# A change to a kernel

A Trainium2 kernel in Tile. Each change is traced through the code before it is run; then its result is given, and at the end why.

## The inputs

From the reference program:

~~~python
D_MODEL = 1024
BATCH = 1
SEQ = 1024
DEPTH = 1
D_MIX = D_MODEL
ATT_HEADS = 8
ATT_KV_HEADS = 2
ATT_HEAD_DIM = D_MIX // 16
ATT_WIDTH = ATT_HEADS * ATT_HEAD_DIM
ATT_KV_WIDTH = ATT_KV_HEADS * ATT_HEAD_DIM
WINDOW = 128
MLSTM_HEADS = 4
MLSTM_WIDTH = D_MIX - ATT_WIDTH
MLSTM_HEAD_DIM = MLSTM_WIDTH // MLSTM_HEADS
MLSTM_CHUNK = 64
QK_CONV_WIDTH = 4
IN_COLS = ATT_WIDTH + 2 * ATT_KV_WIDTH + 4 * MLSTM_WIDTH + 2 * MLSTM_HEADS
X_HEADS = 4
X_HEAD_DIM = D_MODEL // X_HEADS
MEM_LEN = 256
D_FF = 2816
FFN_CONV_WIDTH = 3
RMS_EPS = 1e-6
NEG_BIG = -1e30
kernel_name = 'hybrid_swa_mlstm_convffn_block'
_drawn_inputs = setup_inputs
def setup_inputs(seed: int = 0) -> dict:
    key = jax.random.key(seed)
    ks = jax.random.split(key, 22)
    f32 = jnp.float32
    def nrm(k, shape, scale):
        return jax.random.normal(k, shape, f32) * scale
    def gain(k, shape):
        return 1.0 + 0.02 * jax.random.normal(k, shape, f32)
    L = DEPTH
    f_bias = jnp.linspace(3.0, 6.0, MLSTM_HEADS, dtype=f32)
    return {
        'x': nrm(ks[0], (BATCH, SEQ, D_MODEL), 1.0),
        'mem': nrm(ks[1], (BATCH, MEM_LEN, D_MODEL), 1.0),
        'norm_mix_g': gain(ks[2], (L, D_MODEL)),
        'w_in': nrm(ks[3], (L, D_MODEL, IN_COLS), D_MODEL ** -0.5),
        'b_gate_if': jnp.concatenate(
            [nrm(ks[4], (L, MLSTM_HEADS), 0.1),
             f_bias[None] + nrm(ks[5], (L, MLSTM_HEADS), 0.1)], axis=-1),
        'conv_qk_w': nrm(ks[6], (L, QK_CONV_WIDTH, 2 * MLSTM_WIDTH), QK_CONV_WIDTH ** -0.5),
        'conv_qk_b': nrm(ks[7], (L, 2 * MLSTM_WIDTH), 0.02),
        'attn_sinks': nrm(ks[8], (L, ATT_HEADS), 0.5),
        'w_out': nrm(ks[9], (L, D_MIX, D_MODEL), D_MIX ** -0.5),
        'norm_xattn_g': gain(ks[10], (L, D_MODEL)),
        'norm_mem_g': gain(ks[11], (L, D_MODEL)),
        'wq_x': nrm(ks[12], (L, D_MODEL, X_HEADS * X_HEAD_DIM), D_MODEL ** -0.5),
        'wkv_x': nrm(ks[13], (L, D_MODEL, 2 * X_HEADS * X_HEAD_DIM), D_MODEL ** -0.5),
        'wo_x': nrm(ks[14], (L, X_HEADS * X_HEAD_DIM, D_MODEL), D_MODEL ** -0.5),
        'norm_ffn_g': gain(ks[15], (L, D_MODEL)),
        'w_up': nrm(ks[16], (L, D_MODEL, 2 * D_FF), D_MODEL ** -0.5),
        'conv_ffn_w': nrm(ks[17], (L, FFN_CONV_WIDTH, D_FF), FFN_CONV_WIDTH ** -0.5),
        'conv_ffn_b': nrm(ks[18], (L, D_FF), 0.02),
        'w_down': nrm(ks[19], (L, D_FF, D_MODEL), D_FF ** -0.5),
        'norm_final_g': gain(ks[20], (D_MODEL,)),
    }
def setup_inputs(seed=0):
    import zlib
    import numpy as np
    out = dict(_drawn_inputs(seed))
    spreads = {}
    factors = {'norm_mix_g': 7.131,
     'conv_qk_b': 42.356,
     'attn_sinks': 39.88,
     'norm_xattn_g': 8.0,
     'norm_mem_g': 8.0,
     'norm_ffn_g': 10.735,
     'conv_ffn_b': 30.078,
     'norm_final_g': 25.684}
    for name, (base, spread) in spreads.items():
        noise = np.random.default_rng([zlib.crc32(name.encode()), seed]).standard_normal(out[name].shape)
        drawn = base * np.exp(spread * noise) if base else spread * noise
        out[name] = jnp.asarray(drawn.astype(out[name].dtype))
    for name, factor in factors.items():
        out[name] = (out[name] * factor).astype(out[name].dtype)
    return out
~~~

## The kernel

This version passes the check below. Parts that the changes do not touch are left out, as marked.

~~~python
from contextlib import ExitStack
import concourse.bass as bass
import concourse.tile as tile
from concourse import mybir
from concourse.masks import make_identity
from concourse._compat import with_exitstack
F32 = mybir.dt.float32
F32R = mybir.dt.float32r
AF = mybir.ActivationFunctionType
ALU = mybir.AluOpType
AX = mybir.AxisListType
PSUM = bass.MemoryType.PSUM
DRAM = bass.MemoryType.DRAM
P = 128
S = 1024
D = 1024
KT = D // P
NB = S // P
HALF = 512
NM = 256
FF = 2816
NFF = FF // P
EPS = 1e-6
AH = 8
HD = 64
MH = 4
MD = 128
XH = 4
SLOT = 1024
WSLOT = 1024
NK = NFF // 2
PIECE = {"A11": 0, "S3": 1, "A12": 2, "A22": 3, "S1": 4, "S2": 5, "S4": 6}
class Pinned:
    on = False
    def __init__(self, tc, eng):
        self.tc, self.eng, self.last = tc, eng, None
    def __getattr__(self, name):
        f = getattr(self.eng, name)
        def call(*a, **k):
            ins = f(*a, **k)
            if Pinned.on:
                self.tc.keep_in_program_order(ins)
                self.last = ins.ins
            return ins
        return call
# ... lines 46 to 51 left out
):
    nc = tc.nc
    V, A, G, T = [Pinned(tc, e) for e in (nc.vector, nc.scalar, nc.gpsimd, nc.tensor)]
    const = ctx.enter_context(tc.tile_pool(name="const", bufs=1))
    wpool = ctx.enter_context(tc.tile_pool(name="wpool", bufs=3))
    big = ctx.enter_context(tc.tile_pool(name="big", bufs=33, reuse_waits="tile"))
    scr = ctx.enter_context(tc.tile_pool(name="scr", bufs=1, space=DRAM))
    mm = ctx.enter_context(tc.tile_pool(name="mm", bufs=3, space=PSUM))
    sm = ctx.enter_context(tc.tile_pool(name="sm", bufs=5, space=PSUM))
    def slot(name, dt=F32, pool=None):
        return (pool or big).tile([P, SLOT], dt, tag="t", name=name)
    def full(name, dt=F32, pool=None):
        return slot(name, dt, pool)[:, :S]
    def ps_mm(name):
        return mm.tile([P, HALF], F32, tag="mm", name=name)
    def ps_sm(name):
        return sm.tile([P, HALF], F32, tag="sm", name=name)
    ident = const.tile([P, P], F32, name="ident")
    make_identity(nc, ident)
    ones = const.tile([P, P], F32, name="ones")
    V.memset(ones, 1.0)
    mhalf = const.tile([P, NB], F32, name="mhalf")
    V.memset(mhalf, -0.5)
    warm = const.tile([P, 1], F32, name="warm")
    A.activation(warm, ones[:, 0:1], AF.Square)
    vec = const.tile([P, 160], F32, name="vec")
    A.dma_start(vec, vectors)
    def col(i):
        return vec[:, i:i + 1]
    G_MIX, G_X, G_MEM, G_FFN, C_QK, B_QK, C_FF, B_FF = 0, 8, 16, 24, 32, 64, 72, 138
    bgate = const.tile([P, 8], F32, name="bgate")
    sink = const.tile([P, 8], F32, name="sink")
    nsink = const.tile([P, 8], F32, name="nsink")
    def small_vectors():
        nc.sync.dma_start(bgate, b_gate_if.partition_broadcast(P).rearrange("q o n -> q (o n)"))
        nc.sync.dma_start(sink, attn_sinks.partition_broadcast(P).rearrange("q o n -> q (o n)"))
    wi = [0]
    def load_w(views, width):
        wi[0] += 1
        raw = wpool.tile([P, WSLOT], F32, tag="raw", name=f"raw{wi[0]}")
        hi = wpool.tile([P, WSLOT], F32R, tag="ws", name=f"whi{wi[0]}", bufs=6)
        lo = wpool.tile([P, WSLOT], F32R, tag="ws", name=f"wlo{wi[0]}", bufs=6)
        for fn, src in views:
# ... lines 95 to 102 left out
    def w_cols(w, c0, n, k0=0, kn=KT):
        src = w[k0 * P:(k0 + kn) * P, c0:c0 + n].rearrange("(k p) c -> p k c", p=P)
        hi, lo = load_w([(lambda t: t.rearrange("p (k c) -> p k c", k=kn), src)], kn * n)
        return [t[:, :kn * n].rearrange("p (k c) -> p k c", k=kn) for t in (hi, lo)]
    def three(ps, whi, wlo, ahi, alo, first, last, wstat=True):
        if wstat:
            T.matmul(ps, lhsT=whi, rhs=ahi, start=first, stop=False)
            T.matmul(ps, lhsT=whi, rhs=alo, start=False, stop=False)
            return T.matmul(ps, lhsT=wlo, rhs=ahi, start=False, stop=last)
        else:
            T.matmul(ps, lhsT=ahi, rhs=whi, start=first, stop=False)
            T.matmul(ps, lhsT=ahi, rhs=wlo, start=False, stop=False)
            return T.matmul(ps, lhsT=alo, rhs=whi, start=False, stop=last)
    last = [None]
    def dense_T(w, act, name, n=S, order=None, mid=None):
# ... lines 118 to 129 left out
        return res
    def split_psum(ps, hi, lo, scale=None):
        if scale is None:
            A.copy(hi, ps)
            V.tensor_tensor(lo, ps, hi.bitcast(F32), op=ALU.subtract)
        else:
            A.activation(hi, ps, AF.Copy, scale=scale)
            V.scalar_tensor_tensor(lo, ps, scale, hi.bitcast(F32), op0=ALU.mult, op1=ALU.subtract)
    def split_full(src, name, eng=V):
        hi, lo = full(name + "h", F32R), full(name + "l", F32R)
        A.copy(hi, src)
        eng.tensor_tensor(lo, src, hi.bitcast(F32), op=ALU.subtract)
        return hi, lo
    def rstd_of(dst, src):
        G.tensor_scalar(dst, src, 1.0 / D, EPS, op0=ALU.mult, op1=ALU.add)
        n = dst.shape[1]
        G.tensor_tensor(dst, dst, mhalf[:, 0:1].broadcast_to([P, n]) if n > NB else mhalf[:, :n], op=ALU.pow)
    xT_d = xT.rearrange("(k p) t -> k p t", p=P)
    x1_d = scr.tile([KT, P, S], F32, name="x1_d")
    x2_d = scr.tile([S, D], F32, name="x2_d")
    pc_d = scr.tile([NFF // 2, 7, P, HALF], F32, name="pc_d")
    gate_d = scr.tile([8, S], F32, name="gate_d")
    r1 = const.tile([P, NB], F32, name="r1")
    hT = [(full(f"hh{k}", F32R), full(f"hl{k}", F32R)) for k in range(KT)]
    ssq = const.tile([P, NB], F32, name="ssq")
    xin = [[full(f"xin{hf}_{s}").rearrange("p (q t) -> p q t", q=2) for s in range(4)] for hf in range(2)]
    vraw = [full(f"vraw{s}")[:, :784].rearrange("p (k c) -> p k c", k=2) for s in range(4)]
    def load_x(hf, s):
        nc.sync.dma_start(xin[hf][s], xT_d[2 * s:2 * s + 2, :, hf * HALF:(hf + 1) * HALF].rearrange("k p t -> p k t"))
    Pinned.on = True
# ... lines 160 to 170 left out
    for _ in range(8):
# ... lines 172 to 174 left out
    def gained(hf, k):
        sl = slice(hf * HALF, (hf + 1) * HALF)
        split_psum(xin[hf][k // 2][:, k % 2, :], hT[k][0][:, sl], hT[k][1][:, sl], col(G_MIX + k))
    def squares(hf, s):
        src = xin[hf][s].rearrange("p q t -> p (q t)")
        if s == 0:
            A.activation(sqs[hf], src, AF.Square)
        else:
            t = wpool.tile([P, WSLOT], F32, tag="raw", name=f"sq1_{hf}_{s}")
            A.activation(t, src, AF.Square)
            V.tensor_tensor(sqs[hf], sqs[hf], t, op=ALU.add)
    def root_mean(hf):
        hs = slice(hf * 4, hf * 4 + 4)
        pr = ps_sm(f"pr1_{hf}")
        for i in range(4):
            for q in range(2):
                T.matmul(pr[:, i:i + 1], lhsT=sqs[hf][:, q * HALF + i * P:q * HALF + (i + 1) * P], rhs=ones[:, 0:1],
                         start=q == 0, stop=q == 1)
        V.tensor_copy(ssq[:, hs], pr[:, 0:4])
        rstd_of(r1[:, hs], ssq[:, hs])
    def root_rows(hf):
        dg = full(f"dg1_{hf}")[:, 0:HALF]
        pr = ps_sm(f"prbc{hf}")
        for i in range(4):
            sl = slice(i * P, (i + 1) * P)
            V.tensor_scalar(dg[:, sl], ident, r1[:, hf * 4 + i:hf * 4 + i + 1], None, op0=ALU.mult)
            T.matmul(pr[:, sl], lhsT=ones, rhs=dg[:, sl], start=True, stop=True)
        V.tensor_copy(rbc[:, hf * HALF:(hf + 1) * HALF], pr)
    vparts = []
    def first_weights(s):
        hi, lo = [full(f"v{q}{s}", F32R)[:, :784].rearrange("p (k c) -> p k c", k=2) for q in ("hi", "lo")]
        A.copy(hi, vraw[s])
        V.tensor_tensor(lo, vraw[s], hi.bitcast(F32), op=ALU.subtract)
        vparts.append((hi, lo))
    vs = full("vs").rearrange("p (i c) -> p i c", c=P)
    gat = const.tile([P, NB, 36], F32, name="gat")
# ... lines 211 to 213 left out
    va_last = const.tile([P, MH, 129], F32, name="va_last")
    G.memset(va_last[:, :, 128:129], 1.0)
    def value_tile(h):
        t = slot(f"va{h}")[:, :(NB - 1) * 129].rearrange("p (c d) -> p c d", c=NB - 1)
        G.memset(t[:, :, 128:129], 1.0)
        va[h] = [t[:, c, :] for c in range(NB - 1)] + [va_last[:, h, :]]
# ... lines 220 to 222 left out
    def first_values(hf, s):
        for k in (2 * s, 2 * s + 1):
            if k == KT - 1:
                root_mean(hf)
            whi, wlo = vparts[s]
            for i in range(4):
                if k == 0:
                    pvg[hf][i] = (ps_mm if hf == 0 and i < 3 else ps_sm)(f"pvg{hf}_{i}")
                sl = slice((hf * 4 + i) * P, (hf * 4 + i + 1) * P)
                three(pvg[hf][i][:, 0:392], whi[:, k % 2, :], wlo[:, k % 2, :], hT[k][0][:, sl], hT[k][1][:, sl],
                      k == 0, k == KT - 1, wstat=False)
    def keep_values(hf):
        for j, ps in enumerate(pvg[hf]):
            i = hf * 4 + j
            for h in (0, 1):
                A.activation(va[h][i][:, 0:128], ps[:, h * P:(h + 1) * P], AF.Copy, scale=r1[:, i:i + 1])
            V.tensor_scalar(vs[:, i, :], ps[:, 256:384], r1[:, i:i + 1], None, op0=ALU.mult)
            for q in range(2):
                V.scalar_tensor_tensor(gat[:, i, 32 * q:32 * q + 4], ps[:, 384 + 4 * q:388 + 4 * q], r1[:, i:i + 1],
                                       bgate[:, 4 * q:4 * q + 4], op0=ALU.mult, op1=ALU.add)
# ... lines 243 to 259 left out
    Pinned.on = False
# ... lines 261 to 263 left out
    cat = [None] * KT
    with ExitStack() as actx:
        ap = actx.enter_context(tc.tile_pool(name="ap", bufs=1, reuse_waits="tile"))
        fg = gat[:, :, 32:36]
        e = const.tile([P, NB, 4], F32, name="e")
        V.scalar_tensor_tensor(e, fg, -1.0, fg, op0=ALU.mult, op1=ALU.max)
        A.activation(e, e, AF.Exp, scale=-1.0)
        z = const.tile([P, NB, 4], F32, name="z")
        V.tensor_scalar(z, e, 2.0, None, op0=ALU.add)
        V.reciprocal(z, z)
        V.tensor_tensor(z, z, e, op=ALU.mult)
        z2 = const.tile([P, NB, 4], F32, name="z2")
        V.tensor_tensor(z2, z, z, op=ALU.mult)
        pl = const.tile([P, NB, 4], F32, name="pl")
# ... lines 278 to 280 left out
        V.scalar_tensor_tensor(pl, pl, 1.0, z, op0=ALU.add, op1=ALU.mult)
        V.tensor_scalar(fg, fg, 0.0, None, op0=ALU.min)
        V.scalar_tensor_tensor(fg, pl, -2.0, fg, op0=ALU.mult, op1=ALU.add)
        tok = const.tile([P, NB, 36], F32, name="tok")
        def gate_rows():
# ... lines 286 to 305 left out
            mprev = const.tile([4, NB], F32, name="mprev")
# ... lines 307 to 315 left out
        def gate_columns(both):
            pg = ps_sm("pgt")
            for i in range(NB):
                T.transpose(pg[:, i * 36:(i + 1) * 36], both[:, i * P:(i + 1) * P], ident[0:36, 0:36])
            V.tensor_copy(tok.rearrange("p c h -> p (c h)"), pg[:, 0:NB * 36])
        bias8 = ap.tile([P, AH, 2 * P], F32, name="bias8")
        dist = full("dist")[:, :2 * P]
        G.iota(dist, pattern=[[-1, 2 * P]], base=P, channel_multiplier=1,
               allow_small_or_imprecise_dtypes=True)
        for h in range(AH):
            V.tensor_scalar(bias8[:, h, :], dist, -8.0 * 2.0 ** -(h + 1), None, op0=ALU.mult)
        G.affine_select(bias8, bias8, pattern=[[0, AH], [-1, 2 * P]], compare_op=ALU.is_ge,
                        fill=-8e30, base=P, channel_multiplier=1)
        G.affine_select(bias8, bias8, pattern=[[0, AH], [1, 2 * P]], compare_op=ALU.is_ge,
                        fill=-8e30, base=-1, channel_multiplier=-1)
        inv = MD ** -0.5
        for h in range(MH):
# ... lines 333 to 379 left out
            W = abc.rearrange("p (c t) -> p c t", t=P)
# ... lines 381 to 388 left out
            C = None
            for hf in range(2):
# ... lines 391 to 395 left out
                sc = ap.tile([P, HALF], F32, tag="w2", name=f"sc{h}_{hf}", bufs=8)
# ... lines 397 to 402 left out
                kt = ap.tile([P, HALF], F32, tag="w2", name=f"kt{h}_{hf}", bufs=8)
# ... lines 404 to 408 left out
                for ci in range(4):
# ... lines 410 to 416 left out
                    if c < NB - 1:
                        pu = pn[:, 256:385]
                        T.matmul(pu, lhsT=kt[:, cs], rhs=va[h][c], start=True, stop=True)
                        Cn = ap.tile([P, 129], F32, tag="C", name=f"C{h}_{c}", bufs=3)
# ... lines 421 to 425 left out
                        C = Cn
                    dn = ap.tile([P, 1], F32, tag="dn", name=f"dn{h}_{c}", bufs=4)
# ... lines 428 to 431 left out
                    ho = ap.tile([P, P], F32, tag="ho", name=f"ho{h}_{c}", bufs=3)
# ... lines 433 to 437 left out
        for ps, h0, nn in dense_T(w_cols(win, 512, P), hT, "pk"):
# ... lines 439 to 447 left out
        held, pos = None, [None]
        for j in range(4):
# ... lines 450 to 454 left out
            for ps, h0, nn in dense_T(wq, hT, f"pq{j}"):
# ... lines 456 to 458 left out
                for g in range(2):
                    gs, os = slice(g * HD, (g + 1) * HD), slice((1 - g) * HD, (2 - g) * HD)
                    A.copy(qT[g][gs, sl], t[gs])
                    V.tensor_tensor(qT[g][os, sl], t[gs], qT[g][gs, sl].bitcast(F32), op=ALU.subtract)
            if j == 2:
                for c in (4, 5):
                    cat[c] = split_full(cat[c], f"c{c}", G if c in (4, 6) else V)
            if j < 3:
                cat[j] = full(f"cat{j}")
            else:
                for c in (6, 7, 0, 1):
                    cat[c] = split_full(cat[c], f"c{c}", G if c in (4, 6) else V)
                cat[j] = full("c3h", F32R), full("c3l", F32R)
            skj = sink.rearrange("p (g j) -> p j g", g=2)[:, j, :]
            nskj = nsink.rearrange("p (g j) -> p j g", g=2)[:, j, :]
            def scores(n0, j=j, qT=qT, skj=skj, nskj=nskj):
                lows = [0 if n else P for n in (n0, n0 + 1)]
                tag = f"{j}_{n0}"
                st = ap.tile([P, 24], F32, tag="st", name=f"st{tag}", bufs=4)
# ... lines 478 to 480 left out
                for g in range(2):
                    gs = slice(g * HD, (g + 1) * HD)
                    pss = ps_sm(f"ps{tag}_{g}").rearrange("p (b c) -> p b c", b=2)
                    sg_ = ap.tile([P, HALF], F32, tag="w2", name=f"sS{tag}_{g}", bufs=8)
# ... lines 485 to 506 left out
            def values(n0, got, j=j):
# ... lines 508 to 513 left out
                for g in range(2):
                    pt = ps_sm(f"pt{tag}_{g}").rearrange("p (b k c) -> p b k c", b=2, k=2)
                    pT = ap.tile([P, HALF], F32, tag="w2", name=f"pT{tag}_{g}", bufs=8)
# ... lines 517 to 551 left out
    ep = ectx.enter_context(tc.tile_pool(name="ep", bufs=6, reuse_waits="tile"))
# ... lines 553 to 555 left out
    for i in range(2):
# ... lines 557 to 559 left out
        rm = const.tile([P, 1], F32, name=f"rm{i}")
        A.activation(sq, t, AF.Square, accum_out=rm)
        rstd_of(rm, rm)
        A.activation(t, t, AF.Copy, scale=rm)
# ... lines 564 to 570 left out
    def split_gain(src, name, gain):
        hi, lo = full(name + "h", F32R), full(name + "l", F32R)
        for h0 in range(0, S, HALF):
            sl = slice(h0, h0 + HALF)
            split_psum(src[:, sl], hi[:, sl], lo[:, sl], gain)
        return hi, lo
    def residual_in(dram, ct, name, pool=None):
        t = full(name, pool=pool)
        nc.sync.dma_start(t, dram[ct])
        return t
    def square_sum(acc, src, first):
        if first:
            A.activation(acc, src, AF.Square)
        else:
            t = full("sqt")
            w = src.shape[1]
            A.activation(t[:, :w], src, AF.Square)
            V.tensor_tensor(acc, acc, t[:, :w], op=ALU.add)
    def rstd_cols(acc, name):
        pr = ps_sm(f"pr_{name}")
        for i in range(NB):
            T.matmul(pr[:, i:i + 1], lhsT=acc[:, i * P:(i + 1) * P], rhs=ones[:, 0:1], start=True, stop=True)
        r = const.tile([P, NB], F32, name=f"r_{name}")
        V.tensor_copy(r, pr[:, 0:NB])
        rstd_of(r, r)
        return r
# ... lines 597 to 602 left out
    for ct in range(KT):
# ... lines 604 to 613 left out
        for ps, h0, nn in dense_T(w, cs_, f"py{ct}", order=order):
# ... lines 615 to 623 left out
    for ct in range(KT):
        for ps, _, nn in dense_T(w_cols(wkv, ct * P, P), hmk, f"pkx{ct}", n=NM):
            split_psum(ps, kx[ct // 4][:, ct % 4, :], kx[2 + ct // 4][:, ct % 4, :])
    vx = [full(f"vx{q}", F32R) for q in range(4)]
    for hf in range(2):
# ... lines 629 to 639 left out
    rxs = const.tile([P, NB], F32, name="rxs")
    V.tensor_scalar(rxs, rx, 1.0 / 16.0, None, op0=ALU.mult)
    nrxs = const.tile([P, NB], F32, name="nrxs")
    V.tensor_scalar(nrxs, rx, -1.0 / 16.0, None, op0=ALU.mult)
    oT = []
    held, at = None, [None]
    with tc.tile_pool(name="xp", bufs=3, reuse_waits="tile") as xp:
        for h in range(XH):
# ... lines 648 to 660 left out
            def scores(i0, h=h, qx=qx):
                tag = f"x{h}_{i0}"
                pss = ps_sm(f"ps{tag}").rearrange("p (i m) -> p i m", i=2)
                st = xp.tile([P, 8], F32, tag="st", name=f"st{tag}", bufs=4)
                mx, nm, sums, rd = [st[:, 2 * q:2 * q + 2] for q in range(4)]
                sS = xp.tile([P, 2, NM], F32, tag="sS", name=f"sS{tag}", bufs=3)
# ... lines 667 to 716 left out
    cp = ctx.enter_context(tc.tile_pool(name="cp", bufs=8, reuse_waits="tile"))
    wup, wdn = w_up[0], w_down[0]
    def pair(name, pool=None):
        return full(name, pool=pool).rearrange("p (q t) -> p q t", q=2)
    def split_block(src, name):
        t = full(name, F32R)
        hi, lo = t[:, 0:HALF], t[:, HALF:S]
        A.copy(hi, src)
        V.tensor_tensor(lo, src, hi.bitcast(F32), op=ALU.subtract)
        return hi, lo
    hidden = []
    acts = {n: [None] * 4 for n in ("B11", "B21", "B22", "T1", "T2", "T3", "T4")}
    banks = [0]
    class Up:
        def __init__(self, f):
            self.f = f
            self.w, self.out = {}, {}
            if self.second is wpool:
                self.c1 = wpool.tile([P, WSLOT], F32, tag="raw", name=f"c1_{f}")
            else:
                self.c1 = full(f"c1_{f}", pool=self.second)
            self.load(self.c1, f * P)
        def load(self, t, c0):
            nc.sync.dma_start(t.rearrange("p (k c) -> p k c", k=KT),
                              wup[:, c0:c0 + P].rearrange("(k p) c -> p k c", p=P))
        def split(self, w, act):
            t = wpool.tile([P, WSLOT], F32R, tag="ws", name=f"w{self.f}_{act}", bufs=6)
            hi, lo = t[:, 0:HALF], t[:, HALF:S]
            A.copy(hi, w)
            (G if self.f < 4 else V).tensor_tensor(lo, w, hi.bitcast(F32), op=ALU.subtract)
            self.w[act] = hi, lo
        def product(self, act):
            banks[0] += 1
            ps = (ps_mm if banks[0] % 8 < 3 else ps_sm)(f"pu{self.f}_{act}")
            hi, lo = self.w[act]
            for k in range(4):
                ks = slice(k * P, (k + 1) * P)
                three(ps, hi[:, ks], lo[:, ks], acts[act][k][0], acts[act][k][1], k == 0, k == 3)
            return ps
        def split_first(self):
            self.split(self.c1[:, 0:HALF], "B11")
            self.split(self.c1[:, HALF:S], "B21")
        def load_second(self):
            if self.second is wpool:
                self.c2 = wpool.tile([P, WSLOT], F32, tag="raw", name=f"c2_{self.f}")
            else:
                self.c2 = full(f"c2_{self.f}", pool=self.second)
            self.load(self.c2, FF + self.f * P)
        def first(self, pool):
            self.space(pool)
            self.ps = self.product("B11")
            self.keep_first()
            self.ps = self.product("B21")
            self.add_second()
        def space(self, pool):
            self.u = full(f"fu{self.f}", pool=pool)
        def keep_first(self):
            A.copy(self.u[:, HALF:S], self.ps)
        def add_second(self):
            V.tensor_tensor(self.u[:, 0:HALF], self.ps, self.u[:, HALF:S], op=ALU.add)
        def sums(self, s12, s34):
            a11, a12 = self.c1[:, 0:HALF], self.c1[:, HALF:S]
            a21, a22 = self.c2[:, 0:HALF], self.c2[:, HALF:S]
            s1, s2, s3, s4 = s12[:, 0, :], s12[:, 1, :], s34[:, 0, :], s34[:, 1, :]
            V.tensor_tensor(s1, a21, a22, op=ALU.add)
            V.tensor_tensor(s2, s1, a11, op=ALU.subtract)
            V.tensor_tensor(s4, a12, s2, op=ALU.subtract)
            V.tensor_tensor(s3, a11, a21, op=ALU.subtract)
            self.s = {"T1": s1, "T2": s2, "B22": s4, "T3": s3, "T4": a22}
        def multiply(self, act):
            if act not in self.w:
                self.split(self.s[act], act)
            self.out[act] = self.product(act)
        def combine(self, act):
            ps = self.out[act]
            if act == "T2":
                self.c = pair(f"c{self.f}", big if self.f < 2 else cp)
            c21, c22 = [self.c[:, q, :] for q in range(2)]
            if act == "T2":
                V.tensor_tensor(c21, ps, self.u[:, HALF:S], op=ALU.add)
                V.tensor_tensor(c22, self.out["T1"], c21, op=ALU.add)
            if act == "B22":
                V.tensor_tensor(self.u[:, HALF:S], ps, c22, op=ALU.add)
            if act == "T3":
                V.tensor_tensor(c22, ps, c22, op=ALU.add)
                V.tensor_tensor(c21, ps, c21, op=ALU.add)
            if act == "T4":
                V.tensor_tensor(c21, ps, c21, op=ALU.add)
                if self.f < NFF - 1:
                    self.end()
        def end(self):
            f, u = self.f, self.u
            acc = full(f"fa{f}", pool=cp)
            A.activation(acc, u, AF.Identity, scale=col(C_FF + 2 * NFF + f), bias=col(B_FF + f))
            for d in (1, 2):
                V.scalar_tensor_tensor(acc[:, d:], u[:, :S - d], col(C_FF + (2 - d) * NFF + f), acc[:, d:],
                                       op0=ALU.mult, op1=ALU.add)
            A.activation(acc, acc, AF.Silu)
            (G if self.f < 4 else V).tensor_tensor(acc, acc, self.c.rearrange("p q t -> p (q t)"), op=ALU.mult)
            hidden.append(acc)
            if f % 2:
                self.hidden_sums(f // 2, *hidden[f - 1:f + 1])
        def hidden_sums(self, kp, a, b):
            queue = nc.sync if kp < NK - 1 else G
            a1, a2, b1, b2 = a[:, 0:HALF], a[:, HALF:S], b[:, 0:HALF], b[:, HALF:S]
            t = full(f"hs{kp}", pool=cp)
            s1, s2 = t[:, 0:HALF], t[:, HALF:S]
            def keep(q, n, src):
                queue.dma_start(pc_d[kp, q:q + n].rearrange("q p c -> p q c"), src.rearrange("p (q c) -> p q c", q=n))
            keep(PIECE["A12"], 2, b)
            V.tensor_tensor(s1, a2, b2, op=ALU.add)
            V.tensor_tensor(s2, s1, a1, op=ALU.subtract)
            keep(PIECE["S1"], 2, t)
            V.tensor_tensor(a2, a1, a2, op=ALU.subtract)
            keep(PIECE["A11"], 2, a)
            V.tensor_tensor(b1, b1, s2, op=ALU.subtract)
            keep(PIECE["S4"], 1, b1)
    ups = []
    xps = [[], []]
    rbs = []
    natural = None
    def normed(hf, k, q):
        t = xps[hf][k][:, q, :]
        V.scalar_tensor_tensor(t, t, col(G_FFN + k + 4 * q), rbs[hf], op0=ALU.mult, op1=ALU.mult)
        return t
    def rms_sums(hf, sqf):
        pr = ps_sm(f"prf{hf}")
        for i in range(4):
            T.matmul(pr[:, i:i + 1], lhsT=sqf[:, i * P:(i + 1) * P], rhs=ones[:, 0:1], start=True, stop=True)
        rf = const.tile([P, 4], F32, name=f"rf{hf}")
        V.tensor_copy(rf, pr[:, 0:4])
        rstd_of(rf, rf)
        return rf
    def rms_rows(hf, rf):
        dg = full(f"dgf{hf}")
        prb = ps_sm(f"prfb{hf}")
        for i in range(4):
            sl = slice(i * P, (i + 1) * P)
            V.tensor_scalar(dg[:, sl], ident, rf[:, i:i + 1], None, op0=ALU.mult)
            T.matmul(prb[:, sl], lhsT=ones, rhs=dg[:, sl], start=True, stop=True)
        rbs.append(dg[:, HALF:S])
        V.tensor_copy(rbs[hf], prb)
    for hf in range(2):
        sl = slice(hf * HALF, (hf + 1) * HALF)
        sqf = full(f"sqf{hf}")[:, :HALF]
        for k in range(4):
            xq = pair(f"x2_{hf}_{k}", cp)
            xps[hf].append(xq)
            nc.sync.dma_start(xq, x1_d.rearrange("(q k) p t -> k p q t", q=2)[k][:, :, sl])
            st = full(f"x2s{hf}_{k}").rearrange("p (q c) -> p q c", q=2)
            for q in range(2):
                ct = k + 4 * q
                whi, wlo = w_cols(wo_x[0], ct * P, P)
                last = hf == 1 and ct == KT - 1
                if last:
                    Pinned.on = True
                    for u in ups:
                        u.split_first()
                ps = ps_mm(f"pyx{hf}_{ct}")
                for kk in range(KT):
                    mmi = three(ps, whi[:, kk, :], wlo[:, kk, :], os_[kk][0][:, sl], os_[kk][1][:, sl],
# ... lines 878 to 881 left out
                if hf == 1 and ct == 0:
                    with tc.issue_after(mmi.ins):
                        rms_rows(0, rf)
                    for q_, n in ((0, "B11"), (1, "B21")):
                        for k_ in range(4):
                            acts[n][k_] = split_block(normed(0, k_, q_), f"{n}_{k_}")
                V.tensor_tensor(xq[:, q, :], ps, xq[:, q, :], op=ALU.add)
                square_sum(sqf, xq[:, q, :], ct == 0)
                if last:
                    ups[0].space(big)
                    ups[0].split(ups[0].s["T1"], "T1")
                    ups[0].ps = ups[0].product("B11")
                def natural(hf=hf, k=k, q=q, ct=ct, sl=sl, src=xq[:, q, :], dst=st[:, q, :]):
                    pt = ps_sm(f"ptn{hf}_{k}_{q}")
                    for i in range(4):
                        T.transpose(pt[:, i * P:(i + 1) * P], src[:, i * P:(i + 1) * P], ident)
                    A.copy(dst, pt)
                    nc.sync.dma_start(x2_d[sl, ct * P:(ct + 1) * P].rearrange("(i p) c -> p i c", p=P),
                                      dst.rearrange("p (i c) -> p i c", c=P))
                if last:
                    natural()
            if hf and k == 1:
                Up.second = big
                for f in range(2):
                    ups.append(Up(f))
                    ups[f].load_second()
                    ups[f].sums(pair(f"s{f}_0"), pair(f"s{f}_1"))
                Up.second = wpool
        rf = rms_sums(hf, sqf)
    u0, u1 = ups
    u2 = Up(2)
    u2.load_second()
    ups.append(u2)
    u0.keep_first()
    u1.split(u1.s["T1"], "T1")
    u0.ps = u0.product("B21")
    rms_rows(1, rf)
    u2.split(u2.c1[:, 0:HALF], "B11")
    u2.split(u2.c1[:, HALF:S], "B21")
    u1.space(big)
    u2.space(big)
    b1, b2 = [[xps[0][k][:, q, :] for k in range(4)] for q in range(2)]
    def block(name, make, engs, between=()):
        lows = []
        for k in range(5):
            if k < 4:
                src = make(k)
                t = full(f"{name}_{k}", F32R)
                hi, lo = t[:, 0:HALF], t[:, HALF:S]
                A.copy(hi, src)
                acts[name][k] = hi, lo
                lows.append((lo, src, hi))
            if k:
                lo, src, hi = lows[k - 1]
                engs[k - 1].tensor_tensor(lo, src, hi.bitcast(F32), op=ALU.subtract)
            if k < len(between):
                between[k]()
    def less_b1(q):
        def make(k):
            V.tensor_tensor(b1[k], normed(1, k, q), b1[k], op=ALU.subtract)
            return b1[k]
        return make
    def make_t3(k):
        t = xps[1][k][:, 0, :]
        V.tensor_tensor(t, xps[1][k][:, 1, :], t, op=ALU.subtract)
        return t
    def make_t4(k):
        V.tensor_tensor(b2[k], b2[k], b1[k], op=ALU.subtract)
        return b2[k]
    def multiply(act):
        for u in (u0, u1):
            u.multiply(act)
    def combine(act):
        for u in (u0, u1):
            u.combine(act)
    def start(u, act):
        u.ps = u.product(act)
    def sides(act):
        for u in (u0, u1):
            u.split(u.s[act], act)
    start(u1, "B11")
    block("T1", less_b1(0), (V, G, V, V), (
        u0.add_second,
        lambda: (u1.keep_first(), start(u1, "B21"), start(u2, "B11")),
        lambda: u1.add_second(),
        lambda: (u2.keep_first(), start(u2, "B21")),
        lambda: sides("T2"),
    ))
    multiply("T1")
    block("T2", less_b1(1), (V, G, V, V), (
        lambda: None,
        u2.add_second,
        lambda: sides("B22"),
    ))
    multiply("T2")
    block("B22", lambda k: xps[1][k][:, 1, :], (G, V, G, V))
    block("T3", make_t3, (V, G, V, V), (lambda: sides("T3"),))
    combine("T2")
    multiply("B22")
    block("T4", make_t4, (G, V, G, V), (lambda: None, lambda: sides("T4")))
    combine("B22")
    multiply("T3")
    u2.sums(pair("s2_0", cp), pair("s2_1", cp))
    u2.split(u2.s["T1"], "T1")
    combine("T3")
    multiply("T4")
    combine("T4")
    Pinned.on = False
    def following():
        u = Up(len(ups))
        ups.append(u)
        u.split_first()
        u.load_second()
        u.first(cp)
    for f in range(2, NFF):
        if f > 2:
            ups[f].sums(pair(f"s{f}_0"), pair(f"s{f}_1"))
        for act in ("T1", "T2", "B22", "T3", "T4"):
            ups[f].multiply(act)
            if act != "T1":
                ups[f].combine(act)
        if f < NFF - 1:
            following()
    xr_ = []
    for i in range(NB):
        xr_.append(full(f"x2n{i}"))
        nc.sync.dma_start(xr_[i], x2_d[i * P:(i + 1) * P, :])
    gfb = full("gfb")
    nc.sync.dma_start(gfb, norm_final_g.partition_broadcast(P))
    cols = [slice(0, HALF), slice(HALF, S)]
    U = [pair(f"U{i}") for i in range(2)]
    U = [U[i // 2][:, i % 2, :] for i in range(4)]
    kept = {}
    def rows(kp, odd, h):
        k = 2 * kp + odd
        return wdn[k * P:(k + 1) * P, cols[h]]
    def step(name, piece, kp):
        raw = full(f"dr{name}_{kp}")
# ... lines 1020 to 1023 left out
        if name in ("P5", "P7"):
            other = wpool.tile([P, WSLOT], F32, tag="raw", name=f"do{name}_{kp}")[:, 0:HALF]
# ... lines 1026 to 1034 left out
        hi, lo = [wpool.tile([P, WSLOT], F32R, tag="ws", name=f"d{q}{name}_{kp}", bufs=6) if ring
                  else full(f"d{q}{name}_{kp}", F32R) for q in "hl"]
        A.copy(hi, raw)
        V.tensor_tensor(lo, raw, hi.bitcast(F32), op=ALU.subtract)
        return hi, lo
    def bank(name):
        banks[0] += 1
        return (ps_mm if banks[0] % 8 < 3 else ps_sm)(name)
    def along(ps, i, parts, kp):
        hi, lo = parts
        sl = slice(i * P, (i + 1) * P)
        three(ps, hi[:, HALF:S], lo[:, HALF:S], hi[:, sl], lo[:, sl], kp == 0, kp == NK - 1, wstat=False)
    todo = []
    def work(n):
        while todo and n:
            todo.pop(0)()
            n -= 1
    def multiply_all(name, piece):
        ps = [bank(f"pd{name}_{i}") for i in range(4)]
# ... lines 1054 to 1064 left out
    def later(f, *a):
        todo.append(lambda: f(*a))
    def add(i, h, src, op=ALU.add):
        x = xr_[i][:, cols[h]]
        V.tensor_tensor(x, x, src, op=op)
    ots, mss = {}, {}
    def half_done(i, h, early):
        if i not in ots:
            ots[i] = full(f"ot{i}", pool=cp), full(f"sq{i}", pool=cp)
            mss[i] = const.tile([P, 2], F32, name=f"ms{i}", tag="ms", bufs=8)
        ot, sq = ots[i]
        A.activation(sq[:, cols[h]], xr_[i][:, cols[h]], AF.Square, scale=D ** -0.5, accum_out=mss[i][:, h:h + 1])
        if early:
            G.tensor_scalar(mss[i][:, h:h + 1], mss[i][:, h:h + 1], EPS, None, op0=ALU.add)
            G.tensor_tensor(ot[:, cols[h]], xr_[i][:, cols[h]], gfb[:, cols[h]], op=ALU.mult)
    def root(i):
        ms = mss[i]
        G.tensor_tensor(ms[:, 0:1], ms[:, 1:2], ms[:, 0:1], op=ALU.add)
        G.tensor_tensor(ms[:, 0:1], ms[:, 0:1], mhalf[:, 0:1], op=ALU.pow)
    def finish(i, early):
        ot, r3 = ots[i][0], mss[i][:, 0:1]
        late = 1 - early
        V.scalar_tensor_tensor(ot[:, cols[late]], xr_[i][:, cols[late]], r3, gfb[:, cols[late]],
                               op0=ALU.mult, op1=ALU.mult)
        A.activation(ot[:, cols[early]], ot[:, cols[early]], AF.Copy, scale=r3)
        for h in (late, early):
            (A if h == early and i == NB - 1 else nc.sync).dma_start(
                out[0][i * P:(i + 1) * P, cols[h]], ot[:, cols[h]])
# ... lines 1093 to 1117 left out
    ps = [bank(f"pdP4_{i}") for i in range(4)]
# ... lines 1119 to 1124 left out
    Pinned.on = True
# ... lines 1126 to 1133 left out
    Pinned.on = False
_OUTS = [((1, 1024, 1024), 'float32')]
def kernel(**inputs):
# ... lines 1137 to 1146 left out
    first = _np.concatenate([win[:, 1792:2048], win[:, 640:768], win[:, 2816:2824]], axis=1)
# ... lines 1148 to 1157 left out
    for name, v in ins.items():
        v = _np.ascontiguousarray(v)
        arrays[f"in_{name}_dram"] = v
        args.append(nc.dram_tensor(f"in_{name}_dram", v.shape, _mybir.dt.from_np(v.dtype), kind="ExternalInput").ap())
    for i, (shape, dtype) in enumerate(_OUTS):
        dt = _mybir.dt.from_np(_np.dtype(dtype))
        args.append(nc.dram_tensor(f"out_{i}_dram", shape, dt, kind="ExternalOutput").ap())
# ... lines 1165 to 1170 left out
~~~

## The check

Each version is built for the chip and then run in the instruction-level simulator with its race detector on. The run must end, and the outputs must be finite and agree with the reference within bounds. A version can fail by a data race, a semaphore race, a deadlock, NaN or inf, wrong values, a read of memory that it has not written, or a refusal by the build. The simulator fills memory that was never written with NaN and refuses most reads of bytes that still belong to an earlier tile. Tile gives a tile its slot at its first write; tiles of one tag take their slots in the order in which the code first writes them, while other ready work may be reordered; a deadlock over slots is found when the kernel is built. The race detector takes semaphore waits and drains, with what follows from them, as order. Queue order serves between TensorE's matmuls and transposes, except in the row-tile case below; on another engine it does not order a compute instruction's write after an earlier compute instruction's read, whatever the distance. It also counts as data races, when nothing orders them, two engines on one PSUM bank and 32-partition quadrant, reads included; two matmuls from different row tiles of one tiling mode into one bank and quadrant; and two Pool instructions in which different Q7 cores both read or both write the same 16 partitions, the cores being counted from each operand's start partition. A wait on an engine's compute instruction covers its earlier compute instructions. Most reads of SBUF or PSUM bytes last written under another tensor's name are refused, padding included.

## Change 1, to the kernel above

~~~diff
--- before.py
+++ after.py
@@ -135,10 +135,10 @@
         else:
             A.activation(hi, ps, AF.Copy, scale=scale)
             V.scalar_tensor_tensor(lo, ps, scale, hi.bitcast(F32), op0=ALU.mult, op1=ALU.subtract)
-    def split_full(src, name, eng=V):
+    def split_full(src, name):
         hi, lo = full(name + "h", F32R), full(name + "l", F32R)
         A.copy(hi, src)
-        eng.tensor_tensor(lo, src, hi.bitcast(F32), op=ALU.subtract)
+        V.tensor_tensor(lo, src, hi.bitcast(F32), op=ALU.subtract)
         return hi, lo
     def rstd_of(dst, src):
         G.tensor_scalar(dst, src, 1.0 / D, EPS, op0=ALU.mult, op1=ALU.add)
@@ -462,12 +462,12 @@
                     V.tensor_tensor(qT[g][os, sl], t[gs], qT[g][gs, sl].bitcast(F32), op=ALU.subtract)
             if j == 2:
                 for c in (4, 5):
-                    cat[c] = split_full(cat[c], f"c{c}", G if c in (4, 6) else V)
+                    cat[c] = split_full(cat[c], f"c{c}")
             if j < 3:
                 cat[j] = full(f"cat{j}")
             else:
                 for c in (6, 7, 0, 1):
-                    cat[c] = split_full(cat[c], f"c{c}", G if c in (4, 6) else V)
+                    cat[c] = split_full(cat[c], f"c{c}")
                 cat[j] = full("c3h", F32R), full("c3l", F32R)
             skj = sink.rearrange("p (g j) -> p j g", g=2)[:, j, :]
             nskj = nsink.rearrange("p (g j) -> p j g", g=2)[:, j, :]
@@ -578,11 +578,11 @@
         t = full(name, pool=pool)
         nc.sync.dma_start(t, dram[ct])
         return t
-    def square_sum(acc, src, first):
+    def square_sum(acc, src, first, spare=None):
         if first:
             A.activation(acc, src, AF.Square)
         else:
-            t = full("sqt")
+            t = full("sqt") if spare is None else spare
             w = src.shape[1]
             A.activation(t[:, :w], src, AF.Square)
             V.tensor_tensor(acc, acc, t[:, :w], op=ALU.add)
@@ -743,7 +743,7 @@
             t = wpool.tile([P, WSLOT], F32R, tag="ws", name=f"w{self.f}_{act}", bufs=6)
             hi, lo = t[:, 0:HALF], t[:, HALF:S]
             A.copy(hi, w)
-            (G if self.f < 4 else V).tensor_tensor(lo, w, hi.bitcast(F32), op=ALU.subtract)
+            V.tensor_tensor(lo, w, hi.bitcast(F32), op=ALU.subtract)
             self.w[act] = hi, lo
         def product(self, act):
             banks[0] += 1
@@ -753,56 +753,51 @@
                 ks = slice(k * P, (k + 1) * P)
                 three(ps, hi[:, ks], lo[:, ks], acts[act][k][0], acts[act][k][1], k == 0, k == 3)
             return ps
-        def split_first(self):
-            self.split(self.c1[:, 0:HALF], "B11")
-            self.split(self.c1[:, HALF:S], "B21")
         def load_second(self):
             if self.second is wpool:
                 self.c2 = wpool.tile([P, WSLOT], F32, tag="raw", name=f"c2_{self.f}")
             else:
                 self.c2 = full(f"c2_{self.f}", pool=self.second)
             self.load(self.c2, FF + self.f * P)
-        def first(self, pool):
-            self.space(pool)
-            self.ps = self.product("B11")
-            self.keep_first()
-            self.ps = self.product("B21")
-            self.add_second()
-        def space(self, pool):
-            self.u = full(f"fu{self.f}", pool=pool)
-        def keep_first(self):
-            A.copy(self.u[:, HALF:S], self.ps)
-        def add_second(self):
-            V.tensor_tensor(self.u[:, 0:HALF], self.ps, self.u[:, HALF:S], op=ALU.add)
-        def sums(self, s12, s34):
+        def sums(self, s12, s4):
             a11, a12 = self.c1[:, 0:HALF], self.c1[:, HALF:S]
             a21, a22 = self.c2[:, 0:HALF], self.c2[:, HALF:S]
-            s1, s2, s3, s4 = s12[:, 0, :], s12[:, 1, :], s34[:, 0, :], s34[:, 1, :]
+            s1, s2, s3 = s12[:, 0, :], s12[:, 1, :], a21
             V.tensor_tensor(s1, a21, a22, op=ALU.add)
             V.tensor_tensor(s2, s1, a11, op=ALU.subtract)
             V.tensor_tensor(s4, a12, s2, op=ALU.subtract)
             V.tensor_tensor(s3, a11, a21, op=ALU.subtract)
-            self.s = {"T1": s1, "T2": s2, "B22": s4, "T3": s3, "T4": a22}
-        def multiply(self, act):
+            self.s = {"B22": s4, "T3": s3, "B11": a11, "B21": a12, "T1": s1, "T2": s2, "T4": a22}
+        def ready(self, act):
             if act not in self.w:
                 self.split(self.s[act], act)
+        def multiply(self, act):
+            self.ready(act)
             self.out[act] = self.product(act)
         def combine(self, act):
             ps = self.out[act]
+            if act == "B22":
+                self.u = full(f"fu{self.f}", pool=big if self.f < 3 else cp)
+                A.copy(self.u[:, 0:HALF], ps)
+            if act == "T3":
+                self.c = pair(f"c{self.f}", big)
+                A.copy(self.c[:, 1, :], ps)
+            u12, u11, c22, c21 = self.u[:, 0:HALF], self.u[:, HALF:S], None, None
+            if act != "B22":
+                c22, c21 = [self.c[:, q, :] for q in range(2)]
+            if act == "B11":
+                A.copy(c22, ps)
+            if act == "B21":
+                V.tensor_tensor(u11, ps, c22, op=ALU.add)
             if act == "T2":
-                self.c = pair(f"c{self.f}", big if self.f < 2 else cp)
-            c21, c22 = [self.c[:, q, :] for q in range(2)]
-            if act == "T2":
-                V.tensor_tensor(c21, ps, self.u[:, HALF:S], op=ALU.add)
+                V.tensor_tensor(c22, ps, c22, op=ALU.add)
+                V.tensor_tensor(c21, c21, c22, op=ALU.add)
+                V.tensor_tensor(u12, u12, c22, op=ALU.add)
+                V.tensor_tensor(u12, self.out["T1"], u12, op=ALU.add)
                 V.tensor_tensor(c22, self.out["T1"], c21, op=ALU.add)
-            if act == "B22":
-                V.tensor_tensor(self.u[:, HALF:S], ps, c22, op=ALU.add)
-            if act == "T3":
-                V.tensor_tensor(c22, ps, c22, op=ALU.add)
-                V.tensor_tensor(c21, ps, c21, op=ALU.add)
             if act == "T4":
                 V.tensor_tensor(c21, ps, c21, op=ALU.add)
-                if self.f < NFF - 1:
+                if 2 < self.f < NFF - 1:
                     self.end()
         def end(self):
             f, u = self.f, self.u
@@ -812,7 +807,7 @@
                 V.scalar_tensor_tensor(acc[:, d:], u[:, :S - d], col(C_FF + (2 - d) * NFF + f), acc[:, d:],
                                        op0=ALU.mult, op1=ALU.add)
             A.activation(acc, acc, AF.Silu)
-            (G if self.f < 4 else V).tensor_tensor(acc, acc, self.c.rearrange("p q t -> p (q t)"), op=ALU.mult)
+            V.tensor_tensor(acc, acc, self.c.rearrange("p q t -> p (q t)"), op=ALU.mult)
             hidden.append(acc)
             if f % 2:
                 self.hidden_sums(f // 2, *hidden[f - 1:f + 1])
@@ -832,6 +827,11 @@
             V.tensor_tensor(b1, b1, s2, op=ALU.subtract)
             keep(PIECE["S4"], 1, b1)
     ups = []
+    s4s = {}
+    def s4_tile(f):
+        if f // 2 not in s4s:
+            s4s[f // 2] = pair(f"s4_{f}")
+        return s4s[f // 2][:, f % 2, :]
     xps = [[], []]
     rbs = []
     natural = None
@@ -852,13 +852,13 @@
         prb = ps_sm(f"prfb{hf}")
         for i in range(4):
             sl = slice(i * P, (i + 1) * P)
-            V.tensor_scalar(dg[:, sl], ident, rf[:, i:i + 1], None, op0=ALU.mult)
+            A.activation(dg[:, sl], ident, AF.Copy, scale=rf[:, i:i + 1])
             T.matmul(prb[:, sl], lhsT=ones, rhs=dg[:, sl], start=True, stop=True)
         rbs.append(dg[:, HALF:S])
-        V.tensor_copy(rbs[hf], prb)
+        A.copy(rbs[hf], prb)
     for hf in range(2):
         sl = slice(hf * HALF, (hf + 1) * HALF)
-        sqf = full(f"sqf{hf}")[:, :HALF]
+        sqf = pair(f"sqf{hf}")
         for k in range(4):
             xq = pair(f"x2_{hf}_{k}", cp)
             xps[hf].append(xq)
@@ -870,8 +870,8 @@
                 last = hf == 1 and ct == KT - 1
                 if last:
                     Pinned.on = True
-                    for u in ups:
-                        u.split_first()
+                    for act in ("B22", "T3"):
+                        ups[0].ready(act)
                 ps = ps_mm(f"pyx{hf}_{ct}")
                 for kk in range(KT):
                     mmi = three(ps, whi[:, kk, :], wlo[:, kk, :], os_[kk][0][:, sl], os_[kk][1][:, sl],
@@ -882,15 +882,18 @@
                 if hf == 1 and ct == 0:
                     with tc.issue_after(mmi.ins):
                         rms_rows(0, rf)
-                    for q_, n in ((0, "B11"), (1, "B21")):
-                        for k_ in range(4):
-                            acts[n][k_] = split_block(normed(0, k_, q_), f"{n}_{k_}")
+                    for k_ in range(4):
+                        b22 = normed(0, k_, 1)
+                        acts["B22"][k_] = split_block(b22, f"B22_{k_}")
+                        if k_ == 0:
+                            t3 = pair("t3")
+                        V.tensor_tensor(t3[:, k_ % 2, :], b22, normed(0, k_, 0), op=ALU.subtract)
+                        acts["T3"][k_] = split_block(t3[:, k_ % 2, :], f"T3_{k_}")
                 V.tensor_tensor(xq[:, q, :], ps, xq[:, q, :], op=ALU.add)
-                square_sum(sqf, xq[:, q, :], ct == 0)
+                square_sum(sqf[:, 0, :], xq[:, q, :], ct == 0, sqf[:, 1, :])
                 if last:
-                    ups[0].space(big)
-                    ups[0].split(ups[0].s["T1"], "T1")
-                    ups[0].ps = ups[0].product("B11")
+                    ups[0].multiply("B22")
+                    ups[1].sums(pair("s1"), s4_tile(1))
                 def natural(hf=hf, k=k, q=q, ct=ct, sl=sl, src=xq[:, q, :], dst=st[:, q, :]):
                     pt = ps_sm(f"ptn{hf}_{k}_{q}")
                     for i in range(4):
@@ -905,103 +908,98 @@
                 for f in range(2):
                     ups.append(Up(f))
                     ups[f].load_second()
-                    ups[f].sums(pair(f"s{f}_0"), pair(f"s{f}_1"))
+                ups[0].sums(pair("s0"), s4_tile(0))
                 Up.second = wpool
-        rf = rms_sums(hf, sqf)
+        rf = rms_sums(hf, sqf[:, 0, :])
     u0, u1 = ups
+    u0.combine("B22")
     u2 = Up(2)
     u2.load_second()
     ups.append(u2)
-    u0.keep_first()
-    u1.split(u1.s["T1"], "T1")
-    u0.ps = u0.product("B21")
+    u0.multiply("T3")
+    u1.ready("B22")
+    u1.multiply("B22")
+    u2.sums(pair("s2"), s4_tile(2))
     rms_rows(1, rf)
-    u2.split(u2.c1[:, 0:HALF], "B11")
-    u2.split(u2.c1[:, HALF:S], "B21")
-    u1.space(big)
-    u2.space(big)
-    b1, b2 = [[xps[0][k][:, q, :] for k in range(4)] for q in range(2)]
-    def block(name, make, engs, between=()):
+    u0.combine("T3")
+    u1.combine("B22")
+    u1.ready("T3")
+    u1.multiply("T3")
+    u2.ready("B22")
+    u1.combine("T3")
+    u2.multiply("B22")
+    u2.ready("T3")
+    u2.combine("B22")
+    u2.multiply("T3")
+    b12, b22, b11, b21 = [[xps[hf][k][:, q, :] for k in range(4)] for hf in range(2) for q in range(2)]
+    def block(name, make, between=(), pools=(None,) * 4):
         lows = []
         for k in range(5):
             if k < 4:
                 src = make(k)
-                t = full(f"{name}_{k}", F32R)
+                t = full(f"{name}_{k}", F32R, pool=pools[k])
                 hi, lo = t[:, 0:HALF], t[:, HALF:S]
                 A.copy(hi, src)
                 acts[name][k] = hi, lo
                 lows.append((lo, src, hi))
             if k:
                 lo, src, hi = lows[k - 1]
-                engs[k - 1].tensor_tensor(lo, src, hi.bitcast(F32), op=ALU.subtract)
+                V.tensor_tensor(lo, src, hi.bitcast(F32), op=ALU.subtract)
             if k < len(between):
                 between[k]()
-    def less_b1(q):
+    def less(dst, a, b):
         def make(k):
-            V.tensor_tensor(b1[k], normed(1, k, q), b1[k], op=ALU.subtract)
-            return b1[k]
+            V.tensor_tensor(dst[k], a[k], b[k], op=ALU.subtract)
+            return dst[k]
         return make
-    def make_t3(k):
-        t = xps[1][k][:, 0, :]
-        V.tensor_tensor(t, xps[1][k][:, 1, :], t, op=ALU.subtract)
-        return t
-    def make_t4(k):
-        V.tensor_tensor(b2[k], b2[k], b1[k], op=ALU.subtract)
-        return b2[k]
-    def multiply(act):
-        for u in (u0, u1):
+    three_ups = (u0, u1, u2)
+    def ready(act):
+        return [lambda u=u: u.ready(act) for u in three_ups]
+    def all_of(act):
+        for u in three_ups:
             u.multiply(act)
-    def combine(act):
-        for u in (u0, u1):
+        for u in three_ups:
             u.combine(act)
-    def start(u, act):
-        u.ps = u.product(act)
-    def sides(act):
-        for u in (u0, u1):
-            u.split(u.s[act], act)
-    start(u1, "B11")
-    block("T1", less_b1(0), (V, G, V, V), (
-        u0.add_second,
-        lambda: (u1.keep_first(), start(u1, "B21"), start(u2, "B11")),
-        lambda: u1.add_second(),
-        lambda: (u2.keep_first(), start(u2, "B21")),
-        lambda: sides("T2"),
-    ))
-    multiply("T1")
-    block("T2", less_b1(1), (V, G, V, V), (
-        lambda: None,
-        u2.add_second,
-        lambda: sides("B22"),
-    ))
-    multiply("T2")
-    block("B22", lambda k: xps[1][k][:, 1, :], (G, V, G, V))
-    block("T3", make_t3, (V, G, V, V), (lambda: sides("T3"),))
-    combine("T2")
-    multiply("B22")
-    block("T4", make_t4, (G, V, G, V), (lambda: None, lambda: sides("T4")))
-    combine("B22")
-    multiply("T3")
-    u2.sums(pair("s2_0", cp), pair("s2_1", cp))
-    u2.split(u2.s["T1"], "T1")
-    combine("T3")
-    multiply("T4")
-    combine("T4")
+    nothing = lambda: None
+    block("B11", lambda k: normed(1, k, 0), [nothing, nothing] + ready("B11")[:2] + [lambda: u2.combine("T3")])
+    all_of("B11")
+    block("B21", lambda k: normed(1, k, 1), [nothing] + ready("B21"))
+    all_of("B21")
+    block("T1", less(b12, b12, b11), [nothing] + ready("T1"))
+    all_of("T1")
+    block("T2", less(b22, b22, b12), [nothing] + ready("T2"))
+    for u in three_ups:
+        u.multiply("T2")
+    for u in three_ups:
+        u.ready("T4")
+    block("T4", less(b21, b21, b22), pools=(None, None, cp, cp))
+    def ahead(f):
+        u = Up(f)
+        u.load_second()
+        u.sums(pair(f"s{f}", cp if f == 3 else None), s4_tile(f))
+        ups.append(u)
+    for u in three_ups:
+        u.combine("T2")
+    for u in three_ups:
+        u.multiply("T4")
+    ahead(3)
+    for act in ("B22", "T3"):
+        ups[3].ready(act)
+    for u in three_ups:
+        u.combine("T4")
     Pinned.on = False
-    def following():
-        u = Up(len(ups))
-        ups.append(u)
-        u.split_first()
-        u.load_second()
-        u.first(cp)
-    for f in range(2, NFF):
-        if f > 2:
-            ups[f].sums(pair(f"s{f}_0"), pair(f"s{f}_1"))
-        for act in ("T1", "T2", "B22", "T3", "T4"):
+    for f in range(3, NFF):
+        for act in ("B22", "T3"):
             ups[f].multiply(act)
-            if act != "T1":
-                ups[f].combine(act)
+            ups[f].combine(act)
+        if f == 3:
+            for u in three_ups:
+                u.end()
         if f < NFF - 1:
-            following()
+            ahead(f + 1)
+        for act in ("B11", "B21", "T1", "T2", "T4"):
+            ups[f].multiply(act)
+            ups[f].combine(act)
     xr_ = []
     for i in range(NB):
         xr_.append(full(f"x2n{i}"))
~~~

### Trace

1. The hunks, in order.
   - `split_full`, `split`, `end`: Pool subtracts and multiplies move to V.
   - `square_sum`: takes a `spare`, the second half of `sqf`, in place of `sqt`.
   - `sums`: S3 is written over a21 in `c2`; S4 goes to a tile shared by two f.
   - `combine`: new order B22, T3, B11, B21, T1, T2, T4; `u` and `c` are taken there.
   - `rms_rows`: the diagonal and the row copy move to A.
   - The hf loop: half 0 now gives B22 and T3; `t3` is one tile with two halves.
   - The pinned section: three units at once; blocks B11, B21, T1, T2, T4; T4_2 and T4_3 in `cp`.
   - The main loop starts at f = 3, with `ahead(f + 1)` in the middle.

2. Engine moves. V and A may read and write SBUF, and V takes one PSUM input in `V.tensor_tensor(u11, ps, c22, ...)`. The PSUM limit of one tensor input per V instruction holds in `combine` too: `V.tensor_tensor(u12, self.out["T1"], u12, ...)` has one. `A.copy(rbs[hf], prb)` reads PSUM and writes `dg[:, HALF:S]`, disjoint from `dg[:, 0:HALF]`. Legal.

3. Does the algebra still hold? Half 0 is now column 2: B12 = `xps[0][k][:, 0]`, B22 = `xps[0][k][:, 1]`, and half 1 gives B11 and B21.
   - B22: u12 = P3. T3: c21 = P7. B11: c22 = P1. B21: u11 = P2 + P1.
   - T2: c22 = P6 + P1, c21 = P7 + c22, u12 = P3 + c22 + P5, c22 = P5 + c21. T4: c21 += P4.
   - T1 = B12 - B11, T2 = B22 - T1, T4 = B21 - T2, by `less(b12, b12, b11)`, `less(b22, b22, b12)`, `less(b21, b21, b22)`.

   These are the Winograd sums. u[:, 0:HALF] belongs to half 0 and c[:, 0, :] to half 0, so the token order is right.

4. Is any `normed` applied twice? Half 0 is scaled once for each k and q at hf = 1, ct = 0; half 1 once in blocks B11 and B21. B21 is split before T4 overwrites b21. In `sums`, s1 reads a21 before `s3 = a21` is overwritten, and S3 is an elementwise in-place write. No stale value.

5. `spare`: the first call writes `sqf[:, 0, :]`; later calls write `sqf[:, 1, :]` before reading it. `t[:, :w]` with w = 512 fits. Written before read.

6. Slots of "ws" (6). At the last ct: whi, wlo, u0's B22 and T3, so 4. In each block at most three splits wait; T4 adds three after T2's products are issued. The peak stays within 6.

7. Slots of "raw" (3). At f = 3, `ahead(4)` loads c1_4 into the third slot, and c2_4 must wait for c1_3, whose B11 and B21 splits stand later in the text. Is that a cycle? `Pinned.on` is False there, the splits take "ws" tiles and no "t" tile after `s4`, so they may be issued before the sums of f = 4. On the printed lines this closes.

8. Slots of `cp` (8). The eight `x2_` tiles fill it. T4_2 is first written after `make(0)` and `make(1)` of T4 have read b22[0] and b22[1], the last reads of `xps[0][0]` and `xps[0][1]`. Later T4_2, T4_3, s3, fu3, fa0, fa1, hs0, fa2 make 8, and fa3 reuses a freed one. This closes.

9. Slots of `big` (33) in the pinned section, counted from what must still be read. At the end of block T1:
   - acts B22, T3, B11, B21, T1: 5 x 4 = 20, read up to f = 21;
   - fu0 to fu2 (`pool=big if self.f < 3`) and c0 to c2 (`pair(f"c{self.f}", big)`): 6, read until `end`, so 26;
   - c2_0 and c2_1 (`Up.second = big`), whose a22 is split only by `u.ready("T4")`: 28;
   - s0, s1, s2, whose second halves are split only by `ready("T2")`: 31;
   - the S4 tile of f = 2, which f = 3 also writes in `ahead(3)`: 32.

   c1_0, c1_1, dgf1, sqf1 and S4 of f = 0, 1 have had their last reads. T1_3 therefore fits as the 32nd.

10. Block T2: `[nothing] + ready("T2")`. Trip k = 0: T2_0 is the 33rd tile, and `between[0]` does nothing. Trip k = 1: `t = full("T2_1", F32R)` is first written by `A.copy(hi, src)`. It needs a 34th slot. What can free one?
    - s0 is freed by u0's T2 split, which is `between[1]`, called after this A.copy; its `A.copy(hi, w)` is on A, and `Pinned.on` is True, so A keeps program order.
    - c2_0 and c2_1: `ready("T4")`, later on A.
    - The S4 tile: `ahead(3)`, later still, and its read is an A.copy in `ups[3].ready("B22")`.
    - fu and c: `end` after the pinned section. The acts: f = 21.

    Every release follows the blocked A.copy on A itself.

11. Could the count be one too high? Test each doubtful item. Is fu2 in `cp`? f = 2 is below 3, so it is in `big`. Is c2_2 counted? No, it is in `wpool`. Is S4 of f = 2 separate from f = 0? `f // 2` is 1, so a new pair. Is it still live after u2's B22 split? `s4_tile(3)` returns the same tile and `ahead(3)` writes its other half, so its accessors are not finished. Are s1 and s2 finished after T1? `"T2": s2` is the second half of the same tile. The count stands at 34 against 33.

12. Later trips for check: k = 2 would have s0 free but T2_1 taken, again 34; k = 3 with s1 free is 34 again. In block T4, all three s tiles and both c2 tiles are free: 24 + 6 + 1 + T4_0 + T4_1 = 33, which fits. Only T2 overflows, by one, since each T2 split comes one place after the copy that needs its slot.

13. Weighing. Data order, values and the other pools close. The `big` shortage at T2_1 does not depend on a schedule, as the pin on A fixes the order. The exact workings of `keep_in_program_order` are not printed; its name and use give per-engine order. The forecast is a slot cycle on `big`, found while the kernel is built.

Verdict before the run: it deadlocks (chance of passing: 13 in 100).

### Result

The version deadlocked.

~~~text
DeadlockException: Deadlock detected!
Tile c1_4_7323 (needed by I-7324, InstDMACopy from kernel.py::740) is waiting for a slot of tag 'raw' of pool 'wpool' (bufs=3); all of that tag's slots are held by c1_3_7248, c2_2_6801, c2_3_7250.
Tile T2_1_7109 (needed by I-7110, InstTensorCopy from kernel.py::40) is waiting for a slot of tag 't' of pool 'big' (bufs=33); all of that tag's slots are held by B11_0_6906, B11_1_6909, B11_2_6913, B11_3_6920, B21_0_6975, B21_1_6978, B21_2_6985, B21_3_6992, B22_0_6409, B22_1_6419, B22_2_6428, B22_3_6437, T1_0_7042, T1_1_7045, T1_2_7052, T1_3_7059, T2_0_7106, T3_0_6415, T3_1_6424, T3_2_6433, T3_3_6442, c0_6849, c1_6872, c2_0_6575, c2_1_6579, c2_6927, fu0_6797, fu1_6851, fu2_6890, s0_6581, s1_6776, s2_6832, s4_2_6833.
If the tiles on a line above must be live at the same time, raise bufs= for their tag or give some of them another tag.
  line 1163, in kernel: with _tile.TileContext(nc) as tc:
~~~

## Trying a fix

Step 10 found this fault: T2_1_7109 waits on 'big' while s0_6581, whose T2 split comes one trip too late, holds one of its 33 slots. c1_4_7323 waits behind it, since c2_2_6801 needs `ready("T4")`. Each T2 split must precede the next block copy.

~~~diff
--- before.py
+++ after.py
@@ -968,5 +968,5 @@
     block("T1", less(b12, b12, b11), [nothing] + ready("T1"))
     all_of("T1")
-    block("T2", less(b22, b22, b12), [nothing] + ready("T2"))
+    block("T2", less(b22, b22, b12), ready("T2"))
     for u in three_ups:
         u.multiply("T2")
~~~

After T2_0 the pool is full at 33; u0's split then frees s0 for T2_1, u1's frees s1 for T2_2, u2's frees s2 for T2_3. `ready("T4")` frees c2_0 and c2_1 for T4_0 and T4_1, again 33. "ws" holds three T1 and three T2 splits, 6 of 6. No slot is spare, and a wrong value or a shortage in the later, partly unprinted down phase may have been hidden, but a pass is likelier. Chance of passing: 79 in 100.

The patched version passed the check.

The run confirms that one moved place in the list is enough for the check (not run on a chip). The patch cures the fault and leaves the change whole. All three T2 splits now stand one place earlier, each before the block copy that it used to follow. "Each T2 split must precede the next block copy" is too strong: the count was over by one, so one slot freed elsewhere would serve. No other printed place needs mending.

## Why change 1 failed

A tile takes its slot at its first write; this is from the check. When all slots of the tag are held, the accesses that free one have to be able to run before that write. Where both are on one pinned engine, a freeing read that stands later in the text cannot.

Before the change, `lambda: sides("T2")` stood at the end of block T1, so both units' S2 were split before block T2's first copy, and u2's sums were in `cp`.

On a chip. The build stops while the instructions are being ordered, so no program exists and nothing reaches a chip.

The trace in hindsight. Steps 9 and 10 decided it: 32 live tiles plus `T2_0`, with every release behind the blocked copy. Only the words "on A itself" in step 10 are too wide: the acts are freed by matmuls and the `c` tiles by V's multiply in `end`, and these wait for splits that stand behind that copy on A. The holders in the message settle step 11's doubts, the shared S4 tile included. Step 10 relied on what `keep_in_program_order` does, which is not printed; the reported wait agrees with it. Step 7's raw wait is that of `c2_4` behind `c1_3`, while the message shows `c1_4` waiting; the patched version keeps those lines and passes, so they hold no second fault.

To carry over. When a change keeps more tiles of a tag live or moves their last uses, count at each first write the tiles still to be read or written, and check that the access that frees a slot can run before the write that needs it; where both are on one pinned engine, it must stand earlier in the text. Count a tile shared by two units as held until the last access of either.
